# A change to a kernel

A Trainium2 kernel in raw Bass. Each change is traced through the code before it is run; then its result is given, and at the end why.

## The inputs

From the reference program:

~~~python
D_MODEL = 1024
BATCH = 1
SEQ = 1024
DEPTH = 1
DEC_BATCH = 8
DEC_SEQ = 1
PAST_LEN = 4096
PAGE_SIZE = 128
ATTN_WIDTH = D_MODEL // 2
POOL_WIDTH = D_MODEL - ATTN_WIDTH
N_HEADS = 8
HEAD_DIM = ATTN_WIDTH // N_HEADS
POOL_WINDOWS = (2, 4, 8, 16)
N_POOL_GROUPS = len(POOL_WINDOWS)
POOL_GROUP_DIM = POOL_WIDTH // N_POOL_GROUPS
POOL_STATE_LEN = max(POOL_WINDOWS) - 1
D_FF = -(-8 * D_MODEL // 768) * 256
IN_COLS = 3 * ATTN_WIDTH + N_HEADS + POOL_WIDTH
QBLOCK = 128
DEEPNORM_ALPHA = (2.0 * DEPTH) ** 0.25
DEEPNORM_BETA = (8.0 * DEPTH) ** -0.25
LN_EPS = 1e-5
NEG_INF = -1e30
kernel_name = "hymba_fox_poolformer_deepnorm_step"
~~~

The reference program's inputs, by name, type and shape:

~~~text
x_prompt: float32 [1, 1024, 1024]
x_sample: float32 [8, 1, 1024]
cache_k: float32 [1, 320, 128, 8, 64]
cache_v: float32 [1, 320, 128, 8, 64]
cache_logf: float32 [1, 320, 128, 8]
state_pool: float32 [1, 8, 15, 512]
page_table: int32 [8, 32]
w_in: float32 [1, 1024, 2056]
b_f: float32 [1, 8]
w_pool: float32 [1, 4, 128, 128]
pool_scale: float32 [1, 512]
w_o: float32 [1, 1024, 1024]
ln1_g: float32 [1, 1024]
ln1_b: float32 [1, 1024]
w_gate: float32 [1, 1024, 2816]
w_up: float32 [1, 1024, 2816]
w_down: float32 [1, 2816, 1024]
ln2_g: float32 [1, 1024]
ln2_b: float32 [1, 1024]
~~~

## The kernel

This version passes the check below. Parts that the changes do not touch are left out, as marked.

~~~python
from contextlib import ExitStack
import numpy as np
import concourse.bass as bass
from concourse import mybir
F32 = mybir.dt.float32
F32R = mybir.dt.float32r
I32 = mybir.dt.int32
U32 = mybir.dt.uint32
ALU = mybir.AluOpType
ACT = mybir.ActivationFunctionType
AX = mybir.AxisListType
P = 128
D = 1024
KC = D // P
ROWS = 1024
RT = ROWS // P
NB = 8
H = 8
HD = 64
AW = H * HD
PAIRS = H // 2
STEPS = 2 * RT
GROUPS = 4
STATE = 15
NPAGE = 32
CH = 4
NCH = NPAGE // CH
KP = 2
# ... lines 29 to 35 stand in the diff
FT = DFF // P
SCALE = HD ** -0.5
ALPHA = 2.0 ** 0.25
EPS = 1e-5
NEG = -1e30
HALF = 512
NWT = 3 * PAIRS + GROUPS
WS = 3
OC = 4
OCW = D // OC
XW = ROWS + NB
TH = XW // 3
LASTW = TH - NB
TBANKS = (2, 3, 7)
TILES = list(range(3 * PAIRS)) + [3 * PAIRS + g for g in reversed(range(GROUPS))]
CATORDER = (0, 1, 2, 7, 6, 5, 3, 4)
SLOTS = PAIRS * STEPS
def product_steps():
    share = [RT + 4 - s % RT for s in range(STEPS) for _ in range(2)]
    chunks, last = {}, {}
    for p in range(PAIRS):
        positions = range(3 * p + 3, 3 * p + 6) if p + 1 < PAIRS else range(3 * PAIRS, NWT)
        steps = [(n, m, k) for n in positions for m in range(3) for k in range(KC)]
        at = 0
        for c in range(2 * STEPS):
            to = len(steps) * sum(share[:c + 1]) // sum(share)
            chunks[p, c] = steps[at:to]
            for n, m, k in steps[at:to]:
                last[n] = STEPS * p + c // 2
            at = to
    return chunks, last
CHUNKS, LASTSLOT = product_steps()
ENTRY = {n + WS: x for n, x in LASTSLOT.items() if n + WS < NWT}
MIXSLOT = {STEPS * (PAIRS - 1) + 8: 3, STEPS * (PAIRS - 1) + 11: 2, STEPS * (PAIRS - 1) + 14: 1}
PAIR = 2
NPAIR = FT // PAIR
def segments():
    order = [("G", 0)]
    for j in range(NPAIR):
        order += [("U", 2 * j), ("G", 2 * j + 1), ("U", 2 * j + 1)]
        order += [("G", 2 * j + 2)] if j + 1 < NPAIR else []
        order += [("D", j)]
    begin, end, u = {}, {}, 0
    for seg in order:
        begin[seg] = u
        u += 2 * RT if seg[0] == "D" else KC
        end[seg] = u
    return order, begin, end, u
SEGS, BEGIN, END, UNITS = segments()
END["G", 0] = BEGIN["U", 0] + KC // 2
HRT = RT // 2
OUTPUT = [(i, c) for c in range(OC) for i in range(HRT)]
OUTPUT += [(i, c) for c in (1, 3) for i in range(HRT, RT)] + [(i, c) for i in range(HRT, RT) for c in (2, 0)]
OCHUNK = (0, 1, 2, 3, 0)
OINDEX = {ic: n for n, ic in enumerate(OUTPUT)}
# ... lines 91 to 97 stand in the diff
OWN, COLUMNS, MAXIMUM, KEEP, HEADMAX = WIN - 5, WIN - 3, WIN - 2, WIN - 2, WIN - 1
LATE = NB * NKP - EARLY
KMUL = tuple(2 + ((NB - 1) * WIN - 18) * n // (LATE - 1) for n in range(LATE))
KRED = tuple(u + 3 for u in KMUL)
Q_LOAD = tuple(KMUL[NKP * n + NKP - 1] + 1 for n in range(NB - NE))
ROWMAX, G_LOAD = WIN - 9, WIN - 6
ESLOTS = [x for x in range(8, 48) if x % STEPS not in (0, 1, 11, 12, 13)]
EMUL = tuple(ESLOTS[n * len(ESLOTS) // EARLY] for n in range(EARLY))
ERED = tuple(x + 1 for x in EMUL)
TGROUPS = -(-FT // 4)
TS = 3
def sample_steps():
    order = []
    for g in range(TGROUPS):
        order += [("GU", g, r) for r in range(parts("GU", g))]
        order += [("D", g - 1, r) for r in range(parts("D", g - 1))] if g >= 1 else []
    order += [("D", TGROUPS - 1, r) for r in range(parts("D", TGROUPS - 1))]
    units = {step: TSTART + SPAN_S * n // (len(order) - 1) + 3 * (n >= parts("GU", 0)) for n, step in enumerate(order)}
    return units, [units["GU", g, parts("GU", g) - 1] + 2 for g in range(TGROUPS)]
def parts(kind, g):
    full = 4 * g + 4 <= FT
    return {"GU": (2, 4), "D": (1, 2)}[kind][full]
CSPAD = NB * WIN
MIX, RESID, SQRT1, SCALE1, FACTORS1, OFFSETS1 = (CSPAD + n for n in (2, 11, 12, 13, 14, 18))
TURN1, TURNED1, TSTART = (CSPAD + n for n in (20, 21, 22))
SPAN_S = BEGIN["D", NPAIR - 1] - 11 - TSTART
STEPS_S, SUMS = sample_steps()
STREAM = [("W", n, 0) for n in range(4)] + list(STEPS_S)
TINDEX = {step: n for n, step in enumerate(STREAM)}
SUNIT = {("W", n, 0): MIX + 2 * n for n in range(4)} | STEPS_S
NORM2 = BEGIN["D", NPAIR - 1] + 2
SAMPLE2 = max(SUNIT.values()) + 2
LNVEC2 = BEGIN["U", FT - 1] + 2
LAST = max(SAMPLE2 + 8, NORM2 + 2 * RT + 4)
def weight_order():
    order = [("G", 0, 0), ("U", 0, 0)]
    for j in range(NPAIR):
        f = 2 * j
        if j >= 1:
            order += [("U", f, END["U", f - 1])]
        order += [("G", f + 1, END["G", f]), ("D", f, END["D", j - 1] if j >= 1 else END["G", 0])]
        order += [("U", f + 1, END["U", f]), ("D", f + 1, END["U", f])]
# ... lines 140 to 152 left out
def build(nc, t):
    ctx = ExitStack()
    with ctx:
# ... lines 156 to 159 left out
        XH = sb("XH", [P, KC, XW], F32R)
        XL = sb("XL", [P, KC, XW], F32R)
        WR = sb("WR", [P, WS, D])
        WH = sb("WH", [P, WS, D], F32R)
        WL = sb("WL", [P, WS, D], F32R)
        R2 = sb("R2", [P, 6, D], F32R)
        ACC = sb("ACC", [P, RT, D])
        AR = sb("AR", [P, 10 * D + 16])
# ... lines 168 to 209 left out
        SC_d = nc.dram_tensor("SC_d", (NE, P, NPAGE * H), F32).ap()
        S = PSM[:, 0:2, :].rearrange("p a n -> p (a n)")
        def third(n, m):
            return PSM[:, TBANKS[(3 * n + m) % 3], 0:TH]
        def tile_slot(n):
            return (n + 2) % WS
# ... lines 216 to 229 left out
        def raw_weight(e):
            return (e + 2) % WS
        def weight_slot(kind, f):
            if kind == "D":
                return (WH[:, 2, :], WL[:, 2, :]) if f % 2 == 0 else (R2[:, 4, :], R2[:, 5, :])
            n = "GU".index(kind)
            return WH[:, n, :], WL[:, n, :]
        def weight_source(kind, f):
            return t["ffn"][f, "GUD".index(kind)]
# ... lines 239 to 250 left out
        VST = AR[:, 8 * D:9 * D]
        KN = AR[:, 9 * D:10 * D]
        VN = [ACC[:, 5, :], AR[:, 7 * D:8 * D]]
        QX = ACC[:, 6, :]
        KX = [ACC[:, 7, :], ACC[:, 4, :]]
# ... lines 256 to 260 left out
        scanmask = VN[1]
        cum = PR[:].rearrange("p t h -> p (t h)")[:, 0:P]
        SST = sc[:, 0:NWT * NB].rearrange("p (j b) -> p j b", b=NB)
        KE_SLOTS = [ACC[:, 2, :], ACC[:, 3, :], WR[:, 2, :], WR[:, 1, :]]
        EARLY_SCORES = [PR[:], PDN[:].rearrange("p a q n -> p (a q n)").rearrange("p (t h) -> p t h", h=H)]
        WIN_AT = (8 * D + 8, 9 * D + 16)
        SN = AR[0:NB, 2 * D:2 * D + NWT * P]
# ... lines 268 to 280 left out
        def raw_product(n, m):
            kind, p = n % 3, n // 3
            dst = ACC[:, TILES[n] - 3 * PAIRS + GROUPS, :] if n >= 3 * PAIRS else (QX, KX[p % 2], VST)[kind]
            return dst[:, m * TH:min((m + 1) * TH, ROWS)]
        KR = [AR[:, n * D:(n + 1) * D] for n in range(KS)]
        LATE_SCORES = AR[:, KS * D:(KS + 1) * D].rearrange("p (b t h) -> p b t h", b=4, t=NPAGE)
        def scores_of(b):
            return SC[:] if b < NE or b == NB - 1 else LATE_SCORES[:, b - NE]
# ... lines 289 to 304 left out
        order, torder = ["F"], ["F", ("kn", 0)]
        for x, p, s in slots():
            order += [("s", x)] if x < SLOTS else []
            torder += [("g", x - 4)] if x in (4, 5) else []
            torder += [("vn", p)] if s == 1 and p < PAIRS else []
            torder += [("ct", p - 1)] if s == 2 and p >= 1 else []
            torder += [("kn", p + 1)] if s == 11 and p + 1 < PAIRS else []
# ... lines 312 to 314 left out
        T = numbered(torder + [("ct", PAIRS - 1), ("sn", 0), ("sn", 1), "un"] + [("x1", i) for i in range(RT)])
# ... lines 316 to 319 left out
        def raw_slot(e):
            return e % WS if e < KC + 2 * WS else 0
# ... lines 322 to 325 left out
        xswf_ld, small_ld, raw_ld = sem("xswf_ld"), sem("small_ld"), [sem(f"raw_ld{n}") for n in range(WS)]
# ... lines 327 to 329 left out
        s_full, s_free, pt_full, pt_free, o_full, o_free = (
            sem(n) for n in ("s_full", "s_free", "pt_full", "pt_free", "o_full", "o_free"))
        tb_full, tb_free = sem("tb_full"), sem("tb_free")
# ... lines 333 to 339 left out
        kn_st, vn_st, e_done, inv_done = sem("kn_st"), sem("vn_st"), sem("e_done"), sem("inv_done")
        pads, u_win, u_tail, d_done = sem("pads"), sem("u_win"), sem("u_tail"), sem("d_done")
# ... lines 342 to 348 left out
        ffn_ld = [sem(f"ffn_ld{n}") for n in range(WS)]
# ... lines 350 to 369 left out
        def _(sp):
# ... lines 371 to 379 left out
            for dst, src in ((xs_raw, t["xsT"]), (wf_raw, t["wf"])):
                sp.dma_start(dst, src).then_inc(xswf_ld, 16)
            def entry(e):
                if e >= WS:
                    before = max(n for n in range(e) if raw_slot(n) == raw_slot(e))
                    sp.wait_ge(ent_lo, before + 1)
                if e == 1 or e > KC:
                    src = t["w_in"][TILES[0 if e == 1 else e - KC]]
                else:
                    src = t["xT"][:, max(0, e - 1), :]
                sp.dma_start(WR[:, raw_slot(e), :], src).then_inc(raw_ld[raw_slot(e)], 16)
            def row_bias(p, hh):
                sp.dma_start(NF[hh], negF_d[2 * p + hh:2 * p + hh + 1, :].to_broadcast([P, ROWS])).then_inc(nf_ld[hh], 16)
            for e in range(WS):
                entry(e)
            for dst, src in ((bfc[:], t["bf"]), (scanmask, t["scanmask"]), (cum, t["cum"]),
                             (ident[:], t["ident"]), (causal, t["causal"]), (psc[:], t["pscale"]),
                             (gumask[:], t["gumask"]), (page[:], t["page"]), (LNEW[:], t["newmask"]), (blkmask[:], t["blkmask"])):
                sp.dma_start(dst, src).then_inc(small_ld, 16)
            def query_weights(p):
                if p == 0:
                    sp.wait_ge(ent_lo, KC + WS + 1)
                elif p == 1:
                    sp.wait_ge(ent_lo, KC + 2 * WS)
# ... lines 404 to 420 left out
            for e in range(WS, KC + 2 * WS):
# ... lines 422 to 426 left out
            entry(KC + 2 * WS)
            query_weights(1)
            sp.wait_ge(cons_hi, 2)
            for dst, src in ((RC, t["rcnt"]), (SEL, t["sel"])):
                sp.dma_start(dst, src).then_inc(mix_ld, 16)
            query_weights(2)
            query_weights(3)
            for x, p, s in slots():
                if x == 6:
                    sp.wait_ge(tb_full, T["g", 1] + 1)
# ... lines 437 to 445 left out
                for n in range(2 * WS + 1, NWT):
                    if ENTRY[n - 1] + 2 == x:
# ... lines 448 to 454 left out
                for n in range(KE, EARLY):
                    if ERED[n - KE] == x:
# ... lines 457 to 461 left out
                if x == ERED[-1] + 1:
                    early_scores(NE - 1)
                    sp.wait_ge(k_mul, EARLY)
# ... lines 465 to 469 left out
            def keys(n):
                if n >= KS:
                    pages(EARLY + n, KR, n % KS, t["cache_k"], k_ld, k_red, EARLY + n - KS + 1)
                else:
                    pages(EARLY + n, KR, n, t["cache_k"], k_ld)
            def weight_tile(e):
                kind, f, _ = WORDER[e]
                if e >= WS:
                    sp.wait_ge(ffn_lo, e - WS + 1)
                sp.dma_start(WR[:, raw_weight(e), :], weight_source(kind, f)).then_inc(ffn_ld[raw_weight(e)], 16)
            sp.wait_ge(ent_lo, KC + NWT)
            sp.wait_ge(k_red, EARLY)
# ... lines 482 to 485 left out
            for i in range(HRT):
                if i == 2:
                    sp.wait_ge(tb_full, T["ct", PAIRS - 1] + 1)
                    sp.wait_ge(vn_st, 16 * PAIRS)
# ... lines 490 to 494 left out
            sp.wait_ge(tb_free, T["un"] + 1)
            queries(NE)
# ... lines 497 to 500 left out
            sp.wait_ge(sc_st, 16 * NE)
# ... lines 502 to 533 left out
            for u in range(LAST):
                b, o = divmod(u, WIN)
                for e in range(WS, len(WORDER)):
                    if WORDER[e - WS][2] + 3 == u:
# ... lines 538 to 540 left out
                if u == (NB - 1) * WIN + SUBTRACT + 3:
                    stream_tile(1)
                if u == (NB - 1) * WIN + VLOAD[-1]:
# ... lines 544 to 570 left out
                for c in range(2, NCH + 2):
                    n = b * NCH + c
                    if o == VLOAD[c - 2] and n < NB * NCH:
                        pages(n, VR, n % 2, t["cache_v"], v_ld, v_used, n - 1)
                for n in range(NE + 1, NB):
                    if u == Q_LOAD[n - NE - 1]:
                        queries(n)
                if o == SUBTRACT + 2 and b + 1 < NE:
                    sp.wait_ge(m_sub, 2 * b + 2)
                    sp.dma_start(sc, SC_d[b + 1]).then_inc(sc_ld, 16)
                if o == G_LOAD and b + 2 < NB:
                    sp.wait_ge(m_max, b + 2)
                    sp.dma_start(GB[:].rearrange("p t h -> p (t h)"), G_d[b + 2]).then_inc(gb_ld, 16)
            sp.wait_ge(e_y, 1)
            sp.dma_start(t["y_s"], xs2).then_inc(e_st, 16)
            for i in range(RT):
                if i + 1 < RT:
                    sp.wait_ge(n2_b, i + 1)
                else:
                    sp.wait_ge(n2_last, 1)
                sp.dma_start(t["y_p"][i * P:(i + 1) * P, :], ACC[:, i, :]).then_inc(y_st, 16)
            sp.wait_ge(y_st, 16 * RT)
            sp.wait_ge(e_st, 16)
            sp.wait_ge(misc_st, 16 * 4)
            sp.wait_ge(sn_st, 16 * 3)
            sp.wait_ge(kn_st, 16 * PAIRS)
            sp.wait_ge(vn_st, 16 * PAIRS)
        @block.gpsimd
        def _(pool):
            link = Chain(pool, pool_chain)
            for tile, value in ((ones, 1.0), (PN, 0.0)):
                pool.memset(tile[:], value).then_inc(consts, 1)
            pool.memset(eps[:], EPS).then_inc(consts, 1)
            pool.dma_start(page_row[:], t["page_row"]).then_inc(idx_ld, 16)
            pool.wait_ge(idx_ld, 16)
            for m in range(2):
                pool.indirect_dma_start(LF[:, m, :], None, t["logf"],
                                        bass.IndirectOffsetOnAxis(ap=page_row[:, m:m + 1].bitcast(U32), axis=0)
                                        ).then_inc(logf_ld, 16)
            pool.dma_start(t["p_s"][:, 0:STATE - 1, :], t["state3"][:, 1:STATE, :]).then_inc(misc_st, 16)
            pool.wait_ge(f_done, 2)
            pool.dma_start(negF_d, fnf[:, 0:ROWS]).then_inc(negF_st, 16)
# ... lines 613 to 623 stand in the diff
                    pool.wait_ge(ke_ld[n % KE], 16 * KP * (n // KE + 1))
                    keys = KE_SLOTS[n % KE]
                else:
                    m = n - EARLY
                    pool.wait_ge(k_ld[m % KS], 16 * KP * (m // KS + 1))
                    keys = KR[m % KS]
                if c == 0:
                    pool.wait_ge(qb_ld, 16 * (b + 1))
# ... lines 632 to 647 stand in the diff
                    pool.wait_ge(conv_lo, 6 * (p + 1) + 3)
                for n in range(2 * WS, NWT):
                    if ENTRY[n] + 2 == x and x < ESLOTS[-1]:
                        pool.wait_ge(ent_lo, KC + n + 1)
                for n in range(EARLY):
                    if EMUL[n] == x:
                        multiply(n)
            pool.wait_ge(kn_st, 16 * PAIRS)
            for at in WIN_AT:
                pool.memset(AR[:, at - 8:at], 0.0).then_inc(pads, 1)
            pool.wait_ge(pads, 2)
            for g in reversed(range(GROUPS)):
                n = NWT - 1 - g
                pool.wait_ge(pt_free, 3 * n + 3)
                if g + 1 < GROUPS:
                    pool.wait_ge(s_full, U["w", g + 1] + 1)
                u = ACC[:, GROUPS + g, :]
                pool.tensor_copy(UT[:, g, 0:STATE], u[:, ROWS - STATE:]).then_inc(u_tail, 1)
                at = WIN_AT[0]
                link(pool.tensor_copy(AR[:, at:at + 1], u[:, 0:1]))
                ins = pool.tensor_tensor(AR[:, at + 1:at + ROWS], u[:, 1:], u[:, 0:ROWS - 1], ALU.add)
                for n in range(1, g + 1):
                    link(ins)
                    src, dst = WIN_AT[(n + 1) % 2], WIN_AT[n % 2]
                    ins = pool.tensor_tensor(AR[:, dst:dst + ROWS], AR[:, src:src + ROWS],
                                             AR[:, src - 2 ** n:src + ROWS - 2 ** n], ALU.add)
                ins.then_inc(u_win, 1)
            pool.wait_ge(tb_free, T["un"] + 1)
            pool.dma_start(t["p_p"], UN).then_inc(misc_st, 16)
            pool.wait_ge(tb_free, T["sn", 1] + 1)
            qkv = SN[:, 0:3 * PAIRS * P].rearrange("b (p c n) -> b c p n", p=PAIRS, c=3)
            for c, dst in ((1, t["k_s"]), (2, t["v_s"])):
                pool.dma_start(dst.rearrange("b (p n) -> b p n", p=PAIRS), qkv[:, c]).then_inc(sn_st, 16)
            pool.dma_start(t["p_s"][:, STATE - 1, :], SN[:, 3 * PAIRS * P:]).then_inc(sn_st, 16)
            def rest(e):
                kind, f, _ = WORDER[e]
                hi, lo = weight_slot(kind, f)
                pool.wait_ge(ffn_hi, e + 1)
                pool.tensor_tensor(lo, WR[:, raw_weight(e), :], hi.bitcast(F32), ALU.subtract).then_inc(ffn_lo, 1)
            pool.wait_ge(sc_st, 16 * NE)
            for tile, value in ((PND, 0.0), (PD, 1.0)):
                pool.memset(tile, value).then_inc(consts, 1)
            for e in range(2):
                rest(e)
            pool.wait_ge(n1_b, RT)
            pool.memset(VS, 0.0).then_inc(vs_zero, 1)
            for u in range(UNITS):
                for e in range(2, len(WORDER)):
                    if WORDER[e][2] + 1 == u:
                        rest(e)
                if u in KMUL:
                    multiply(EARLY + KMUL.index(u))
# ... lines 700 to 705 left out
        def _(act):
            def entry_hi(e):
                act.wait_ge(raw_ld[raw_slot(e)], raw_count(e))
                if e == 1 or e > KC:
                    n = 0 if e == 1 else e - KC
                    if n >= WS:
                        act.wait_ge(pt_full, 3 * (n - WS) + 3)
                    dst = WH[:, tile_slot(n), :]
                else:
                    dst = XH[:, max(0, e - 1), 0:ROWS]
                act.copy(dst, WR[:, raw_slot(e), :]).then_inc(ent_hi, 1)
            def keep(n, m):
                act.wait_ge(pt_full, 3 * n + m + 1)
                if n == 0:
                    act.wait_ge(small_lo, 2)
                elif 3 <= n < 3 * PAIRS:
                    kind, p = n % 3, n // 3
                    if kind == 0:
                        act.wait_ge(conv_lo, 6 * (p - 1) + 4)
                    elif kind == 2:
                        act.wait_ge(tb_full, T["vn", p - 1] + 1)
                    elif p >= 2:
                        act.wait_ge(conv_lo, 6 * (p - 2) + 6)
                        act.wait_ge(tb_full, T["kn", p - 2] + 1)
                elif n >= 3 * PAIRS:
                    g = TILES[n] - 3 * PAIRS
                    if g == 0:
                        act.wait_ge(tb_full, T["kn", PAIRS - 1] + 1)
                    act.wait_ge(conv_lo, 6 * (PAIRS - 1) + (6 if g == 0 else 4) if g in (0, 2) else 6 * (PAIRS - 1))
                    if g == 1:
                        act.wait_ge(ob_full, O["pv", SLOTS - STEPS - 1] + 1)
                        act.wait_ge(vn_st, 16 * (PAIRS - 1))
                if m < 2:
                    act.copy(raw_product(n, m), third(n, m)).then_inc(pt_free, 1)
                else:
                    act.copy(SST[:, TILES[n], :], third(n, m)[:, LASTW:])
                    act.copy(raw_product(n, m), third(n, m)[:, 0:LASTW]).then_inc(pt_free, 1)
            def query_hi(p, hh):
                a = slice(64 * hh, 64 * hh + 64)
                act.wait_ge(pt_free, 9 * p + 3)
                if p >= 1:
                    act.wait_ge(s_full, U["s", STEPS * (p - 1) + RT * hh + RT - 1] + 1)
                act.copy(R2[a, 3 * hh, :], QX[a, :]).then_inc(conv_hi, 1)
            def key_hi(p, hh, n):
                a, b = slice(64 * hh, 64 * hh + 64), slice(64 - 64 * hh, 128 - 64 * hh)
                act.wait_ge(pt_free, 9 * p + 6)
# ... lines 752 to 762 stand in the diff
                    act.wait_ge(g_st, 16 * NB)
                elif p == 2:
                    act.wait_ge(k_red, EARLY)
                act.copy(ACC[:, p, :], TB).then_inc(tb_free, 1)
            def output_hi(m):
                act.wait_ge(wo_ld, 16 * (m + 1))
                if m == 0:
                    act.wait_ge(pt_full, 3 * (NWT - 1))
                elif m < 3:
                    act.wait_ge(pt_full, 3 * NWT)
                    act.wait_ge(s_full, U["s", SLOTS - 1] + 1)
                else:
                    act.wait_ge(o_full, OINDEX[(HRT - 1, 0) if m == 3 else (RT - 1, 1)] + 1)
                hi = (WH[:, 0:2, :], R2[:, 0:2, :], R2[:, 4:6, :], WH[:, 0:2, :], R2[:, 0:2, :])[m]
                act.copy(hi, WR[:, 0:2, :]).then_inc(wo_hi, 1)
            def cat_rows_hi(half, k):
                act.wait_ge(pt_full, 3 * NWT)
                if k < PAIRS:
                    act.wait_ge(tb_free, T["ct", k] + 1)
                else:
                    act.wait_ge(s_free, U["w", k - GROUPS] + 1)
                hc = slice(half * HALF, (half + 1) * HALF)
                act.copy(XH[:, k, hc], ACC[:, k, hc]).then_inc(cat_hi, 1)
            act.wait_ge(xswf_ld, 32)
            act.copy(XH[:, :, ROWS:], xs_raw.rearrange("p (k n) -> p k n", k=KC)).then_inc(small_hi, 1)
            act.copy(wfH[:].rearrange("p k n -> p (k n)"), wf_raw).then_inc(small_hi, 1)
            for e in range(KC + WS):
                entry_hi(e)
            act.wait_ge(small_ld, 16 * 10)
            act.copy(identR[:], ident[:]).then_inc(cons_hi, 1)
            act.copy(causalR[:], causal).then_inc(cons_hi, 1)
            for m in range(3):
                keep(0, m)
            act.wait_ge(f_z, 1)
            act.activation(fb, fa, ACT.Exp, scale=-1.0).then_inc(f_t, 1)
            query_hi(0, 0)
            act.wait_ge(f_u, 1)
            act.activation(fa, fnf, ACT.Ln).then_inc(f_l, 1)
            for m in range(3):
                keep(1, m)
            key_hi(0, 0, 0)
            key_hi(0, 0, 1)
            query_hi(0, 1)
            key_hi(0, 1, 0)
            key_hi(0, 1, 1)
            entry_hi(KC + WS)
            for m in range(3):
                keep(2, m)
            key_rows(0)
            entry_hi(KC + WS + 1)
            entry_hi(KC + WS + 2)
            for x, p, s in slots():
                if x < SLOTS:
                    w = (x % RT + 1) * P
                    act.wait_ge(s_free, U["s", x] + 1)
                    act.activation(L[x % 2][:, 0:w], L[x % 2][:, 0:w], ACT.Exp, scale=-1.0,
                                   bias=negm[:, x % 2:x % 2 + 1], accum_out=rsum[:, x % 2:x % 2 + 1]
# ... lines 820 to 825 stand in the diff
                    for n, m, k in CHUNKS[p, 2 * s]:
                        if k == KC - 1:
                            keep(n, m)
                v = x - 1
                if 0 <= v < SLOTS and v % 2:
                    w = (v % RT + 1) * P
                    act.wait_ge(tb_full, T["t", v] + 1)
                    if v >= 2:
                        act.wait_ge(ob_full, O["pv", v - 2] + 1)
                    act.copy(PT[1][:, 0:w], TB[:, 0:w]).then_inc(tb_free, 1)
                if x < SLOTS:
                    for n, m, k in CHUNKS[p, 2 * s + 1]:
                        if k == KC - 1:
                            keep(n, m)
                if s == 10 and p + 1 < PAIRS:
                    query_hi(p + 1, 0)
                if s in (11, 12) and p + 1 < PAIRS:
                    key_hi(p + 1, 0, s - 11)
                if s == 15 and p + 1 < PAIRS:
                    query_hi(p + 1, 1)
                if s == 0 and 1 <= p < PAIRS:
                    key_hi(p, 1, 0)
                    key_hi(p, 1, 1)
                for n in range(2 * WS, NWT):
                    if ENTRY[n] == x:
                        entry_hi(KC + n)
                if x == SLOTS - 3:
                    output_hi(0)
            for k in CATORDER[:3]:
                cat_rows_hi(0, k)
            keep_pair(PAIRS - 1)
            for k in CATORDER[3:]:
                cat_rows_hi(0, k)
            output_hi(1)
            for k in CATORDER:
                cat_rows_hi(1, k)
            output_hi(2)
            def tile_hi(e):
                kind, f, _ = WORDER[e]
                act.wait_ge(ffn_ld[raw_weight(e)], 16 * (e // WS + 1))
                if e < 2:
                    act.wait_ge(o_full, OINDEX[RT - 1, 3] + 1)
# ... lines 868 to 879 left out
            def rows_hi(v):
                act.wait_ge(tb_full, T["x1", v] + 1)
# ... lines 882 to 947 left out
            for u in range(LAST):
                b, o = divmod(u, WIN)
# ... lines 950 to 978 left out
        def _(pe):
# ... lines 980 to 983 left out
            def claim_tb(n):
                if n >= 1:
                    pe.wait_ge(tb_free, n)
# ... lines 987 to 1007 left out
            def turn(src, n=RT):
                for i in range(n):
                    ins = pe.transpose(TB[:, i * P:(i + 1) * P], src(i), ident[:])
# ... lines 1011 to 1032 left out
            claim_tb(T["kn", 0])
# ... lines 1034 to 1052 left out
            def weighted_values(v):
# ... lines 1054 to 1056 left out
                pe.wait_ge(tb_free, T["t", v] + 1)
                pe.wait_ge(tb_free, T["vn", p] + 1)
                for kt in range(i + 1):
                    ins = pe.matmul(ob[:, 0:HD], PT[v % 2][:, kt * P:(kt + 1) * P],
                                    VN[p % 2][:, kt * P + hh * HD:kt * P + hh * HD + HD],
                                    start=(kt == 0), stop=(kt == i))
                ins.then_inc(ob_full, 1)
            def turn_pair(p):
                claim_tb(T["ct", p])
# ... lines 1066 to 1084 left out
            for x, p, s in slots():
# ... lines 1086 to 1095 left out
                if x in (4, 5):
                    pe.wait_ge(ob_free, O["c"] + 1)
                    claim_tb(T["g", x - 4])
                    turn(lambda h: LS[:, x - 4, h * P:(h + 1) * P]).then_inc(tb_full, 1)
                if s == 1 and p < PAIRS:
                    claim_tb(T["vn", p])
# ... lines 1102 to 1105 left out
                if s == 11 and p + 1 < PAIRS:
                    claim_tb(T["kn", p + 1])
# ... lines 1108 to 1113 left out
                if 0 <= v < SLOTS:
                    claim_tb(T["t", v])
# ... lines 1116 to 1124 left out
            def turn_sample(m):
                pe.wait_ge(pt_free, 3 * NWT)
                claim_tb(T["sn", m])
# ... lines 1128 to 1138 left out
            claim_tb(T["un"])
# ... lines 1140 to 1150 left out
            def rows_turn(v):
                claim_tb(T["x1", v])
# ... lines 1153 to 1186 left out
            def first_unit(u):
# ... lines 1188 to 1191 left out
                if n == 0:
                    pe.wait_ge(tb_free, T["x1", HRT * (half + 1) - 1] + 1)
# ... lines 1194 to 1204 left out
            def product_unit(kind, f, k):
                hi, lo = weight_slot(kind, f)
                bank, x = (0, 2)["GU".index(kind)], (XH, XL)
# ... lines 1208 to 1262 left out
            def decode(u):
                b, o = divmod(u, WIN)
# ... lines 1265 to 1268 left out
                elif o in VALUES:
                    c = VALUES.index(o)
# ... lines 1271 to 1317 left out
            def sample(u):
                if u in SUMS:
                    sample_sum(SUMS.index(u))
# ... lines 1321 to 1328 left out
            for seg in SEGS:
                kind, x = seg
                for n in range(2 * RT if kind == "D" else KC):
                    u = BEGIN[seg] + n
                    if u < NB * WIN:
# ... lines 1334 to 1346 left out
        def _(dve):
            link = Chain(dve, dve_chain)
            def entry_lo(e):
                dve.wait_ge(ent_hi, e + 1)
                if e == 1 or e > KC:
                    n = 0 if e == 1 else e - KC
                    hi, lo = WH[:, tile_slot(n), :], WL[:, tile_slot(n), :]
                else:
                    hi, lo = (part[:, max(0, e - 1), 0:ROWS] for part in (XH, XL))
                dve.tensor_tensor(lo, WR[:, raw_slot(e), :], hi.bitcast(F32), ALU.subtract).then_inc(ent_lo, 1)
            def query_lo(p, hh):
                a, b = slice(64 * hh, 64 * hh + 64), slice(64 - 64 * hh, 128 - 64 * hh)
                dve.wait_ge(conv_hi, 6 * p + 3 * hh + 1)
                dve.tensor_tensor(R2[b, 3 * hh, :], QX[a, :], R2[a, 3 * hh, :].bitcast(F32), ALU.subtract
                                  ).then_inc(conv_lo, 1)
            def key_lo(p, hh, n):
                a, b = slice(64 * hh, 64 * hh + 64), slice(64 - 64 * hh, 128 - 64 * hh)
                dve.wait_ge(conv_hi, 6 * p + 3 * hh + 2)
                dve.tensor_tensor(R2[(a, b)[n], 3 * hh + 2, :], KX[p % 2][a, :], R2[a, 3 * hh + 1, :].bitcast(F32),
                                  ALU.subtract).then_inc(conv_lo, 1)
            def reduce_keys(n):
                b, c = divmod(n, NKP)
                dve.wait_ge(k_mul, n + 1)
                if n < EARLY:
                    if c == 0 and b >= 2:
                        dve.wait_ge(sc_st, 16 * (b - 1))
                    keys, out = KE_SLOTS[n % KE], EARLY_SCORES[b % 2]
                else:
                    if n == EARLY:
                        dve.wait_ge(sn_st, 16 * 3)
                    if n == (NB - 1) * NKP:
                        dve.wait_ge(m_sub, 2 * NE)
                    keys, out = KR[(n - EARLY) % KS], scores_of(b)
                dve.tensor_reduce(out[:, c * KP:(c + 1) * KP, :].rearrange("p j h -> p (j h)"),
                                  keys.rearrange("p (a n) -> p a n", n=HD), AX.X, ALU.add).then_inc(k_red, 1)
# ... lines 1382 to 1407 left out
            def keep_sample(m):
                dve.wait_ge(tb_full, T["sn", m] + 1)
                dve.tensor_copy(SN[:, m * D:(m + 1) * D], TB[0:NB, :]).then_inc(tb_free, 1)
# ... lines 1411 to 1415 left out
            for e in range(KC + WS):
                entry_lo(e)
            dve.wait_ge(small_ld, 16 * 10)
            link(dve.memset(fone, 1.0))
            dve.wait_ge(s_full, U["F"] + 1)
            dve.wait_ge(tb_full, T["F"] + 1)
            for m, bank in enumerate((0, 1, 4)):
                ins = dve.tensor_scalar(fz[:, m * TH:(m + 1) * TH], PSM[0:H, bank, 0:TH], bfc[:], None, ALU.add)
                ins.then_inc(tb_free if m == 2 else s_free if m == 1 else dve_chain, 1)
            link.n += 1
            dve.wait_ge(dve_chain, link.n)
            dve.wait_ge(s_free, 1)
            dve.wait_ge(tb_free, 1)
            dve.scalar_tensor_tensor(out=fa, in0=fz, scalar=-1.0, in1=fz, op0=ALU.mult, op1=ALU.max).then_inc(f_z, 1)
            dve.wait_ge(f_t, 1)
            dve.tensor_scalar(fnf, fb, 1.0, None, ALU.add).then_inc(f_u, 1)
            query_lo(0, 0)
            dve.wait_ge(f_l, 1)
            link(dve.tensor_scalar(fnf, fnf, -1.0, None, ALU.add))
            link(dve.tensor_tensor(fnf, fb, fnf, ALU.subtract))
            link(dve.tensor_tensor(fa, fa, fnf, ALU.add))
            link(dve.tensor_single_scalar(fz, fz, 0.0, ALU.min))
            dve.tensor_tensor(fz, fz, fa, ALU.subtract).then_inc(f_done, 1)
            dve.wait_ge(f_done, 1)
            link(dve.tensor_tensor_scan(fnf[:, 0:ROWS], fone, fz[:, 0:ROWS], 0.0, ALU.mult, ALU.subtract))
            dve.tensor_scalar(fnf[:, 0:ROWS], fnf[:, 0:ROWS], 1.0 / SCALE, None, ALU.mult).then_inc(f_done, 1)
            key_lo(0, 0, 0)
            key_lo(0, 0, 1)
            dve.wait_ge(ob_full, O["ft"] + 1)
            dve.wait_ge(small_lo, 2)
            link(dve.tensor_copy(f_rows.rearrange("p i h -> p (i h)"), OB[:, 0:RT * H]))
            dve.tensor_copy(f_new[:], OB[0:NB, RT * H:(RT + 1) * H]).then_inc(ob_free, 1)
            query_lo(0, 1)
            key_lo(0, 1, 0)
            key_lo(0, 1, 1)
            for n in range(WS):
                entry_lo(KC + WS + n)
            for x, p, s in slots():
                if x < SLOTS:
                    hh, i = s // RT, s % RT
                    w = (i + 1) * P
                    dve.wait_ge(s_full, U["s", x] + 1)
                    if i == 0:
                        dve.wait_ge(nf_ld[hh], 16 * (p + 1))
                    if x >= 2:
# ... lines 1461 to 1466 stand in the diff
                if x in (3, 5):
                    m = (x - 3) // 2
                    dve.wait_ge(ob_full, O["q", m] + 1)
                    dve.tensor_copy(QB[0:NB, 2 * m * P:(2 * m + 2) * P], OB[0:NB, 0:2 * P]).then_inc(ob_free, 1)
                if x == 2:
                    dve.wait_ge(suf_scan, 2)
                    dve.wait_ge(ob_full, O["c"] + 1)
                    for m in range(2):
                        ls = LS[:, m, :].rearrange("p (h k) -> p h k", h=H)
                        tot = OB[:, m * H:(m + 1) * H].rearrange("p (h o) -> p h o", o=1).to_broadcast([P, H, P])
                        ins = dve.tensor_tensor(ls, tot, ls, ALU.subtract)
                    ins.then_inc(ob_free, 1)
                if x in (4, 5):
                    m = x - 4
                    dve.wait_ge(tb_full, T["g", m] + 1)
                    dve.tensor_copy(GT[:, m, :].rearrange("p (r h) -> p r h", h=H),
                                    TB.rearrange("p (h r) -> p r h", h=H)).then_inc(tb_free, 1)
                if s == 1 and p < PAIRS:
                    dve.wait_ge(tb_full, T["vn", p] + 1)
                    if p >= 2:
                        dve.wait_ge(vn_st, 16 * (p - 1))
                    dve.tensor_copy(VN[p % 2], TB).then_inc(tb_free, 1)
                v = x - 1
                if 0 <= v < SLOTS:
                    if v % 2 == 0:
                        w = (v % RT + 1) * P
                        dve.wait_ge(tb_full, T["t", v] + 1)
                        if v >= 2:
                            dve.wait_ge(ob_full, O["pv", v - 2] + 1)
                        dve.tensor_copy(PT[0][:, 0:w], TB[:, 0:w]).then_inc(tb_free, 1)
                    dve.wait_ge(e_done, v + 1)
# ... lines 1498 to 1503 stand in the diff
                if v >= 0:
                    q, r = divmod(v, STEPS)
                    hh, i = r // RT, r % RT
                    dve.wait_ge(ob_full, O["pv", v] + 1)
                    dve.wait_ge(inv_done, v + 1)
                    if r == 0 and q >= 1:
                        dve.wait_ge(tb_full, T["ct", q - 1] + 1)
                    dve.tensor_scalar(AO[:, i * P + hh * HD:i * P + hh * HD + HD], OB[:, 0:HD],
                                      rinv[:, v % 2:v % 2 + 1], None, ALU.mult).then_inc(ob_free, 1)
                if x < 2:
                    dve.wait_ge(logf_ld, 32)
# ... lines 1515 to 1535 stand in the diff
                    output_lo(0)
            def output(n):
                i, c = OUTPUT[n]
                dve.wait_ge(o_full, n + 1)
                cols = slice(c * OCW, (c + 1) * OCW)
                dve.scalar_tensor_tensor(out=ACC[:, i, cols], in0=(XR if i < HRT else ACC)[:, i, cols], scalar=ALPHA,
                                         in1=output_bank(n), op0=ALU.mult, op1=ALU.add).then_inc(o_free, 1)
            def statistics(i, rows, src, done):
                for half in range(2):
                    ins = dve.bn_stats(st[0:rows, half, :], src[:, half * HALF:(half + 1) * HALF])
                link(ins)
                link(dve.bn_aggr(mv[0:rows, i, :], st[0:rows, :, :].rearrange("p a n -> p (a n)")))
                dve.tensor_scalar(sd[0:rows, i, 1:2], mv[0:rows, i, 1:2], EPS, None, ALU.add).then_inc(done, 1)
            def inverse(i, rows, done):
                link(dve.reciprocal(rs[0:rows, i, 0:1], sd[0:rows, i, 0:1]))
                dve.scalar_tensor_tensor(out=rs[0:rows, i, 1:2], in0=mv[0:rows, i, 0:1], scalar=-1.0,
                                         in1=rs[0:rows, i, 0:1], op0=ALU.mult, op1=ALU.mult).then_inc(done, 1)
            def half_statistics(i, half):
                return dve.bn_stats(st[:, half, :], ACC[:, i, half * HALF:(half + 1) * HALF])
            def row_scale(i):
                link(dve.bn_aggr(mv[:, i, :], st[:].rearrange("p a n -> p (a n)")))
                dve.tensor_scalar(sd[:, i, 1:2], mv[:, i, 1:2], EPS, None, ALU.add).then_inc(n1_var, 1)
                if i == 0:
                    dve.wait_ge(ln1_ld, 32)
                link(dve.scalar_tensor_tensor(out=ACC[:, i, :], in0=ACC[:, i, :], scalar=mv[:, i, 0:1], in1=LG,
                                              op0=ALU.subtract, op1=ALU.mult))
            def row_shift(i):
                dve.wait_ge(n1_sd, i + 1)
                dve.reciprocal(rs[:, i, 0:1], sd[:, i, 0:1]).then_inc(n1_rs, 1)
                dve.wait_ge(n1_rs, i + 1)
                dve.scalar_tensor_tensor(out=ACC[:, i, :], in0=ACC[:, i, :], scalar=rs[:, i, 0:1], in1=LB,
                                         op0=ALU.mult, op1=ALU.add).then_inc(n1_b, 1)
            def rows_lo(v):
                cols = slice(v * P, (v + 1) * P)
                dve.wait_ge(x1_hi, v + 1)
                dve.tensor_tensor(XL[:, :, cols], TB.rearrange("p (k n) -> p k n", k=KC),
                                  XH[:, :, cols].bitcast(F32), ALU.subtract).then_inc(tb_free, 1)
            def row_maximum(b):
                score = scores_of(b)
                if b < NE:
                    dve.wait_ge(sc_ld, 16 * (b + 1))
                else:
# ... lines 1578 to 1594 left out
            def sample_inputs():
                dve.wait_ge(tb_free, T["sn", 1] + 1)
# ... lines 1597 to 1615 left out
            dve.wait_ge(tb_full, T["un"] + 1)
            dve.wait_ge(k_red, EARLY)
            dve.tensor_copy(UN, TB[0:STATE, 0:AW]).then_inc(tb_free, 1)
# ... lines 1619 to 1671 left out
            def sum_probabilities(b):
                dve.wait_ge(m_exp, b * 2 + 2)
                link(dve.tensor_reduce(psum_row[:], PR[:].rearrange("p t h -> p h t"), AX.X, ALU.add))
                for dst, src, rows in ((PD, psum_row, P), (PND, PN, NB)):
                    dve.tensor_copy(dst[0:rows, :, 0:H], src[0:rows, :].rearrange("p (o h) -> p o h", o=1
# ... lines 1677 to 1706 left out
            def decode(u):
                b, o = divmod(u, WIN)
# ... lines 1709 to 1725 left out
                if u in KRED:
                    reduce_keys(EARLY + KRED.index(u))
# ... lines 1728 to 1782 left out
            for u in range(LAST):
# ... lines 1784 to 1794 left out
                if u < NB * WIN:
# ... lines 1796 to 1798 left out
                if u == (NB - 2) * WIN + ROWMAX + 2:
                    link(dve.memset(CSP, 0.0))
                if u == (NB - 1) * WIN + SUBTRACT + 2:
# ... lines 1802 to 1836 left out
def kernel(x_prompt, x_sample, cache_k, cache_v, cache_logf, state_pool, page_table, w_in, b_f, w_pool, pool_scale,
# ... lines 1838 to 1855 left out
        for n, (kind, g, r) in enumerate(STREAM):
# ... lines 1857 to 1888 left out
    ins = {
        "xT": chunked(x.T), "xsT": chunked(xs.T).reshape(P, -1), "x": x, "xs": xs,
        "w_in": tiles(pair_order, P), "wf": chunked(wf).reshape(P, -1), "bf": arr["b_f"].reshape(H, 1),
        "w_pool": arr["w_pool"][0].transpose(1, 0, 2), "pscale": arr["pool_scale"].reshape(GROUPS, P).T,
# ... lines 1893 to 1897 left out
        "page": table.reshape(1, -1), "page_row": table.reshape(2, P).T,
# ... lines 1899 to 1904 left out
    outs = {"y_p": (ROWS, D), "y_s": (NB, D), "k_p": (ROWS, AW), "v_p": (ROWS, AW), "f_p": (ROWS, H), "p_p": (STATE, AW),
# ... lines 1906 to 1915 left out
    return (r["y_p"].reshape(1, ROWS, D), r["y_s"].reshape(NB, 1, D),
            r["k_p"].reshape(1, 1, ROWS, H, HD), r["v_p"].reshape(1, 1, ROWS, H, HD), r["f_p"].reshape(1, 1, ROWS, H),
            r["p_p"].reshape(1, 1, STATE, AW), r["k_s"].reshape(1, NB, 1, H, HD), r["v_s"].reshape(1, NB, 1, H, HD),
            r["f_s"].reshape(1, NB, 1, H), r["p_s"].reshape(1, NB, STATE, AW))
~~~

## The check

Each version is built for the chip and then run in the instruction-level simulator with its race detector on. The run must end, and the outputs must be finite and agree with the reference within bounds. A version can fail by a data race, a semaphore race, a deadlock, NaN or inf, wrong values, a read of memory that it has not written, or a refusal by the build. The simulator fills memory that was never written with NaN and refuses most reads of bytes that still belong to an earlier tile. The race detector takes semaphore waits and drains, with what follows from them, as order. Queue order serves between TensorE's matmuls and transposes, except in the row-tile case below; on another engine it does not order a compute instruction's write after an earlier compute instruction's read, whatever the distance. It also counts as data races, when nothing orders them, two engines on one PSUM bank and 32-partition quadrant, reads included; two matmuls from different row tiles of one tiling mode into one bank and quadrant; and two Pool instructions in which different Q7 cores both read or both write the same 16 partitions, the cores being counted from each operand's start partition. A wait on an engine's compute instruction covers its earlier compute instructions. Most reads of SBUF or PSUM bytes last written under another tensor's name are refused, padding included.

## Change 1, to the kernel above

~~~diff
--- before.py
+++ after.py
@@ -29,7 +29,7 @@
 NKP = NPAGE // KP
 KS = 3
 KE = 4
-NE = 3
+NE = 4
 EARLY = NE * NKP
 POOL_PAGES = 320
 DFF = 2816
@@ -91,7 +91,7 @@
 ROWEND = {max(OINDEX[i, c] for c in range(OC)): i for i in range(RT)}
 TURN = {18: 0, 19: 1, 21: 2, 22: 3, 29: 4}
 TURN_U = {0: 5, 4: 6, 8: 7}
-WIN = 48
+WIN = 46
 SPREAD, SUBTRACT, EXPONENT, SUM, DENOM, INVERT = 1, 2, 3, 5, 11, 12
 VALUES = tuple(9 + (WIN - 16) * c // (NCH - 1) for c in range(NCH))
 VLOAD = tuple(o + 1 for o in VALUES)
@@ -613,11 +613,6 @@
             pool.wait_ge(ob_free, O["ft"] + 1)
             pool.dma_start(t["f_p"].rearrange("(i p) h -> p i h", p=P), f_rows).then_inc(misc_st, 16)
             pool.dma_start(t["f_s"], f_new[:]).then_inc(misc_st, 16)
-            def store_rows(kind, p):
-                pool.wait_ge(tb_free, T[kind, p] + 1)
-                src, dst, stored = (KN, t["k_p"], kn_st) if kind == "kn" else (VN[p % 2], t["v_p"], vn_st)
-                pool.dma_start(dst[:, p * P:(p + 1) * P].rearrange("(i q) n -> q i n", q=P),
-                               src.rearrange("q (i n) -> q i n", i=RT)).then_inc(stored, 16)
             def multiply(n):
                 b, c = divmod(n, NKP)
                 if n < EARLY:
@@ -632,16 +627,11 @@
                 keys = keys.rearrange("p (j n) -> p j n", j=KP)
                 pool.tensor_tensor(keys, keys, QB[:].rearrange("p (o n) -> p o n", o=1).to_broadcast([P, KP, AW]),
                                    ALU.mult).then_inc(k_mul, 1)
-            store_rows("kn", 0)
             for x, p, s in slots():
                 if x == 6:
                     pool.wait_ge(tb_free, T["g", 1] + 1)
                     for b in range(NB):
                         pool.dma_start(G_d[b], GT[:, b // 4, (b % 4) * NPAGE * H:(b % 4 + 1) * NPAGE * H]).then_inc(g_st, 16)
-                if s == 3 and p < PAIRS:
-                    store_rows("vn", p)
-                if s == 13 and p + 1 < PAIRS:
-                    store_rows("kn", p + 1)
                 if s == 2 and 1 <= p < PAIRS - 1:
                     pool.wait_ge(conv_lo, 6 * p + 6)
                 if s == 14 and p + 1 < PAIRS - 1:
@@ -752,11 +742,17 @@
                 if p >= 1:
                     act.wait_ge(s_full, U["s", STEPS * (p - 1) + RT * hh + RT - 1] + 1)
                 act.copy(R2[(a, b)[n], 3 * hh + 1, :], KX[p % 2][a, :]).then_inc(conv_hi, 1)
+            def store_rows(kind, p):
+                act.wait_ge(tb_free, T[kind, p] + 1)
+                src, dst, stored = (KN, t["k_p"], kn_st) if kind == "kn" else (VN[p % 2], t["v_p"], vn_st)
+                act.dma_start(dst[:, p * P:(p + 1) * P].rearrange("(i q) n -> q i n", q=P),
+                              src.rearrange("q (i n) -> q i n", i=RT)).then_inc(stored, 16)
             def key_rows(p):
                 act.wait_ge(tb_full, T["kn", p] + 1)
                 if p >= 1:
                     act.wait_ge(kn_st, 16 * p)
                 act.copy(KN, TB).then_inc(tb_free, 1)
+                store_rows("kn", p)
             def keep_pair(p):
                 act.wait_ge(tb_full, T["ct", p] + 1)
                 if p == 0:
@@ -820,6 +816,8 @@
                                    ).then_inc(e_done, 1)
                 if s == 2 and p >= 1:
                     keep_pair(p - 1)
+                if s == 3 and p < PAIRS:
+                    store_rows("vn", p)
                 if s == 11 and p + 1 < PAIRS:
                     key_rows(p + 1)
                 if x < SLOTS:
@@ -1461,6 +1459,18 @@
                         dve.wait_ge(tb_full, T["t", x - 2] + 1)
                     dve.tensor_tensor_reduce(L[x % 2][:, 0:w], S[:, 0:w], NF[hh][:, 0:w], -SCALE, 3e38,
                                              ALU.add, ALU.min, negm[:, x % 2:x % 2 + 1]).then_inc(s_free, 1)
+                if s == 11 and p + 1 < PAIRS:
+                    query_lo(p + 1, 0)
+                if s in (12, 13) and p + 1 < PAIRS:
+                    key_lo(p + 1, 0, s - 12)
+                if s == 0 and 1 <= p < PAIRS:
+                    query_lo(p, 1)
+                if s == 1 and 1 <= p < PAIRS:
+                    key_lo(p, 1, 0)
+                    key_lo(p, 1, 1)
+                for n in range(2 * WS, NWT):
+                    if ENTRY[n] + 1 == x:
+                        entry_lo(KC + n)
                 for n in range(EARLY):
                     if ERED[n] == x and EMUL.index(EMUL[n]) == n:
                         reduce_keys(n)
@@ -1498,6 +1508,9 @@
                     if v >= 2:
                         dve.wait_ge(ob_free, O["pv", v - 2] + 1)
                     dve.reciprocal(rinv[:, v % 2:v % 2 + 1], rsum[:, v % 2:v % 2 + 1]).then_inc(inv_done, 1)
+                for n in range(EARLY):
+                    if ERED[n] == x and EMUL.index(EMUL[n]) != n:
+                        reduce_keys(n)
                 if x in MIXSLOT:
                     mixer_output(MIXSLOT[x])
                 v = x - 2
@@ -1515,21 +1528,6 @@
                     link(dve.tensor_tensor_scan(LS[:, x, :], scanmask, LF[:, x, :], 0.0, ALU.mult, ALU.add))
                     dve.tensor_copy(suftot[:, x, :], LS[:, x, :].rearrange("p (h k) -> p h k", h=H)[:, :, P - 1]
                                     ).then_inc(suf_scan, 1)
-                if s == 11 and p + 1 < PAIRS:
-                    query_lo(p + 1, 0)
-                if s in (12, 13) and p + 1 < PAIRS:
-                    key_lo(p + 1, 0, s - 12)
-                if s == 0 and 1 <= p < PAIRS:
-                    query_lo(p, 1)
-                if s == 1 and 1 <= p < PAIRS:
-                    key_lo(p, 1, 0)
-                    key_lo(p, 1, 1)
-                for n in range(2 * WS, NWT):
-                    if ENTRY[n] + 1 == x:
-                        entry_lo(KC + n)
-                for n in range(EARLY):
-                    if ERED[n] == x and EMUL.index(EMUL[n]) != n:
-                        reduce_keys(n)
                 if x + 1 in MIXSLOT:
                     mixer_input(MIXSLOT[x + 1])
                 if x == SLOTS - 2:
~~~

### Trace

1. The hunks in order.
   - `NE = 4`: EARLY goes 48→64, LATE 80→64. It touches SC_d's shape, EARLY_SCORES (PR, PDN), LATE_SCORES, EMUL/ERED, KMUL/KRED and Q_LOAD.
   - `WIN = 46`: VALUES, VLOAD, OWN, ROWMAX, G_LOAD, CSPAD and all the sample units.
   - Pool's `store_rows` definition is removed, with its tb_free wait and DMAs on kn_st and vn_st.
   - Pool's calls are removed: kn 0 before the slots, vn at s==3, kn at s==13.
   - `store_rows` is added on ACT (KN, VN), called from `key_rows`.
   - ACT calls it for vn at s==3.
   - DVE's `query_lo`, `key_lo` and `entry_lo` move up, right after the score reduction.
   - DVE's non-first `reduce_keys` moves up before the mixer.
   - The old DVE lines are removed.

2. NE, early part. ESLOTS has 27 entries (8,9,10,14,15,18..26,30,31,34..42,46,47), and EMUL[n] = ESLOTS[27n//64]. First: n=0 at 8. Middle: n=31 at 26. Last: n=63 at 47, so ERED[-1]=48, unchanged. At most three n share a slot, so n-4 always lies in an earlier slot than n, and the four KE_SLOTS can turn over. `dve.wait_ge(sc_st, 16 * (b - 1))` for b=3 asks 32, the store of b=1, which frees PDN. The lines that issue those stores are left out. `keep_pair(2)` at x=50 waits `k_red, EARLY` = 64, met in DVE slot 48. No cycle shows.

3. NE, late part. LATE_SCORES has four b entries; b=4..6 use 0..2. KMUL[n] = 2+304n//63: 2, then 74 at n=15, 306 at n=63, all distinct. KRED[63]=309, while row_maximum(7) is due at 6*46+37=313. For b=6 KRED[47]=231 against 267. Q_LOAD has four entries and three are used. SC_d[1..3] are loaded at u=4, 50 and 96. DVE's first write for b=7 (KRED[48]=236) waits `m_sub, 2 * NE` = 8, which b=3 should raise at 140. These counts close.

4. WIN. VALUES = 9,13,17,21,26,30,34,39; OWN=41, ROWMAX=37, KEEP=44. The last VALUES stays two before OWN, and 11 and 12 stay free for DENOM and INVERT. CSPAD=368, TSTART=390, SPAN_S=501-390=111. 33 steps are at least three units apart, so SUMS (+2) fall between them. The last step is 504, SAMPLE2=506, NORM2=514, LAST=534. The printed schedule holds together; much of the PE decode is left out.

5. The DVE moves. Could an earlier wait close a cycle? `query_lo(p+1, 0)` at s==11 needs ACT's `query_hi` of s==10. `key_lo` at s 12 and 13 needs `key_hi` of s 11. `key_lo(p, 1, ..)` at s==1 needs ACT's s==0. `entry_lo` at ENTRY[n]+1 needs `entry_hi` at ENTRY[n]. `query_lo(p, 1)` at s==0 needs ACT's s==15. Each awaited item is in an earlier ACT slot, which needs nothing from DVE's present one. ENTRY is 4,9,15,20,25,31,36,41,47,51, and SP's load for n comes at ENTRY[n-1]+2, before ENTRY[n]. No deadlock.

6. The new ACT stores themselves. `key_rows` copies KN with a tb_free increment, and the store waits `tb_free, T[kind, p] + 1`, so the DMA follows the completed copy. The next copy waits `kn_st, 16 * p`. VN is written by DVE at s==1, and ACT's s==3 store waits for that tb_free. DVE's rewrite for p>=2 waits `vn_st, 16 * (p - 1)`. At x=49 that is 32, and the third store (x=35) shares that count with the second. The Trainium skill's DMA page warns that two DMAs in flight on one semaphore can meet a wait jointly. That shared count is a possible fault, not newly made by the queue move: Pool issued the same two stores with no completion wait between them. SP and ACT may both issue HWDGE copies; no cast or accumulate is asked.

7. The removed Pool block took waits with it. Pool used to pass `pool.wait_ge(tb_free, T["vn", 3] + 1)` at x=51 before leaving the slots. What stands between Pool and its next writes now? Pool's remaining slot waits are: `T["g", 1]` at x=6; conv_lo at s==2 for p=1,2 and at s==14 for p+1<3; ent_lo at ENTRY[n]+2, the last at 43; and the ke_ld and qb_ld waits of `multiply`, up to n=63. Load 63 is issued in SP's iteration ERED[59]=43. Then comes `pool.wait_ge(kn_st, 16 * PAIRS)` = 64.

8. What does kn_st 64 prove? The fourth kn store is issued by `key_rows(3)` at s==11, p=2, so x=43. It proves ACT reached that point of slot 43 and PE had turned the keys. It proves nothing about slot 49.

9. Pool's next instruction for `WIN_AT = (8 * D + 8, 9 * D + 16)` is `pool.memset(AR[:, at - 8:at], 0.0)`: AR columns 8D..8D+7, then 9D+8..9D+15. The second pair of addresses is in KN, whose last store is covered by kn_st. The first is in `VST = AR[:, 8 * D:9 * D]`, columns 0..7.

10. Who touches VST late? `raw_product` gives VST for kind 2. Tile 11 (p=3) is the last. Its m=0 copy ends with step index 55 of pair 2's 72. The share total is 272; chunk 2s of s=11 reaches 72*211//272 = 55 steps, chunk 2s+1 reaches 58. So `keep(11, 0)` runs in ACT slot 43's second chunk, after `key_rows(3)` has issued the store. It writes VST columns 0..343. PE turns the values at `if s == 1 and p < PAIRS: claim_tb(T["vn", p])`, x=49 for p=3. The transpose lines are left out, but ACT's wait on `T["vn", p-1]` before rewriting VST fits that read.

11. Does any remaining Pool wait reach `keep(11, 0)`? kn_st is incremented by a DMA issued before that copy. Load 63 depends on key reductions about slot 43 and on the key slot being free. DVE slot 43 needs `s_full` for 43 and S-side events, not pt_free of tile 11. DVE's query and key conversions for p=3 at slots 43..45 are not awaited by Pool, since its conv_lo waits exclude p+1=3. The ent_lo wait at 43 concerns ENTRY 41. Even if a hidden SP wait covered the ACT write, the PE turn at 49 would need an event of slot 49 or later. SP's iteration 49 work is not awaited by Pool: its multiplies end with load 63, and the memset follows at once.

12. Do later Pool accesses repair it? `pool.wait_ge(pt_free, 3 * n + 3)` with n=12 asks 39. That increment comes in ACT slot 51 after the vn 3 store's tb_free wait, so the window adds are ordered. That wait stands after the memset, so it does not protect the eight padding columns.

13. Weighing. The write and read of VST[:, 0:8] for pair 3 against Pool's memset have no semaphore path in the printed code. The fault exists on every schedule because it is a missing edge, whatever the actual times. Nothing earlier shows a certain hang or an illegal operand. In the simulator the memset could also zero raw values, but the race detector should report first. The shared vn_st count of step 6 ranks below. The forecast is a data race on AR columns 8D..8D+7, between Pool's padding memset and the last pair's value tile (ACT write, PE transpose).

Verdict before the run: it fails with a data race (chance of passing: 6 in 100).

### Result

The version failed with a data race.

~~~text
RaceCondition: Single-core race (core 0)
WRITE(AR) without proper synchronization with prior op WRITE(AR) which is Activation instruction #170, but this WRITE is only synchronized with Activation instructions through #168.
Prior Instruction I-8726 : ACT TensorCopy wait:S[tb_full]>=42 out=[dt.float32@AR_set+8192:[[10256, 128], [1, 344]]] in=[dt.float32@PSM_set+1024:[[4096, 128], [1, 344]]]  update:S[pt_free]++1
Current Instruction I-7991 :  PL Memset wait:S[kn_st]>=64 out=[dt.float32@AR_set+8192:[[10256, 128], [1, 8]]] mode=Const constant=0  update:S[pads]++1
~~~

## Trying a fix

Steps 7 to 11 found it: Activation #170, the 344-column copy at AR_set+8192, is `keep(11, 0)` into VST, and the eight-column memset waits only `kn_st` >= 64. Pool needs back the wait on `T["vn", PAIRS - 1]` that its removed `store_rows` gave; the stores stay on ACT.

~~~diff
--- before.py
+++ after.py
@@ -644,4 +644,5 @@
                         multiply(n)
             pool.wait_ge(kn_st, 16 * PAIRS)
+            pool.wait_ge(tb_free, T["vn", PAIRS - 1] + 1)
             for at in WIN_AT:
                 pool.memset(AR[:, at - 8:at], 0.0).then_inc(pads, 1)
~~~

DVE raises this `tb_free` count after PE has turned the last value tile, so the ACT copies and the PE read precede the memset. DVE reaches it in slot 49, and its key reductions up to there need only multiplies Pool has already issued, so no cycle appears. The `kn_st` wait still guards KN. The risk is a second fault in the left-out decode lines under `NE = 4` and `WIN = 46`, or in the shared `vn_st` count. Chance of passing: 80 in 100.

The patched version passed the check.

The pass confirms that the named race is gone and that no later fault shows; the patched version was not run on a chip. The patch cures the fault and gives up no part of the change: Pool again waits for DVE's copy of the last values, as before. A wait for `vn_st` at 64 there would also do, but would hold Pool until the last store lands. That the turn follows all of ACT's copies rests on left-out PE lines.

## Why change 1 failed

The deciding rule is that engines are ordered only by semaphores, which is from the Trainium skill's overview. Before the change, Pool's own `store_rows("vn", 3)` at x=51 waited for DVE's copy of the turned values, and that wait protected the pad columns as well as the store.

A chip would be exposed too: a memset between ACT's copy and the turn zeroes values, and one before ACT's copy loses the zero pad.

The trace in hindsight. The forecast of the failure was right, on the columns and both engines. Steps 7 to 11 decided it, and they hold; the chunk bounds of step 10, 55 and 58, recount.

Step 3's place for the last row maximum, its `m_sub` count and step 10's reading of the transpose rested on left-out lines. The pass of the patched version settles for the simulator that the moved DVE blocks, `NE = 4` and `WIN = 46` raise no fault. That version also keeps the shared `vn_st` count of step 6; the pass leaves open whether that can harm a chip.

To carry over. When a block that stores a buffer moves to another engine, list each wait that leaves with it and check which of the old engine's later reads and writes that wait had ordered. A wait on the moved store's semaphore covers that store and what was ordered before it was issued, but not what its engine issues after it.
